# A change to a kernel

A Trainium2 kernel in raw Bass. Each change is traced through the code before it is run; then its result is given, and at the end why.

## The inputs

From the reference program:

~~~python
D_MODEL = 2048
BATCH = 1
SEQ = 256
DEPTH = 1
CHUNK = 64
HEAD_DIM = 128
N_HEADS_SB = 8
N_HEADS_CA = 8
W_SB = N_HEADS_SB * HEAD_DIM
W_CA = N_HEADS_CA * HEAD_DIM
LEFT_CHUNKS = 8
BAND = (LEFT_CHUNKS + 1) * CHUNK
REL_CLIP = 128
N_REL = REL_CLIP + CHUNK
Q_BLOCK = 128
D_FF = -(-8 * D_MODEL // (3 * 256)) * 256
D_PLE = 256
EPS = 1e-6
NEG = -1e30
IN_COLS = 3 * W_SB + 3 * W_CA + 2 * D_MODEL
DEPTH_2 = 2
N_MEM = 256
SC_WIDTH = 1024
SC_KERNEL = 3
SSD_HEADS = 32
SSD_HEAD_DIM = 64
SSD_WIDTH = SSD_HEADS * SSD_HEAD_DIM
SSD_STATE = 128
SSD_GROUPS = 4
SSD_CONV = 4
SSD_CHUNK = 128
SSD_CONV_DIM = SSD_WIDTH + 2 * SSD_GROUPS * SSD_STATE
DT_MIN = 0.001
DT_MAX = 0.1
MLA_HEADS = 16
MLA_Q_RANK = 768
MLA_KV_RANK = 512
MLA_NOPE = 128
MLA_ROPE = 64
MLA_V = 128
MLA_WIDTH = MLA_HEADS * MLA_V
ROPE_THETA = 10000.0
MEM_HEADS = 4
MEM_HEAD_DIM = 128
MEM_WIDTH = MEM_HEADS * MEM_HEAD_DIM
EVEN_IN = sum(EVEN_SPLITS)
EVEN_OUT = SC_WIDTH + SSD_WIDTH + MEM_WIDTH
def setup_inputs(seed=0):
    out = dict(first_inputs(seed))
    for name, value in second_inputs(seed + 1).items():
        if name != "x":
            out[name + "_2"] = value
    return out
def setup_inputs(seed=0):
    import zlib
    import numpy as np
    out = dict(_drawn_inputs(seed))
    spreads = {}
    factors = {'g_ple': 5.52,
     'mem_norm_w_2': 8.0,
     'ssd_conv_b_2': 6.653,
     'mem_k0_2': 3.869,
     'mem_v0_2': 3.078,
     'norm1_w_2': 6.241,
     'mla_q_norm_w_2': 8.0,
     'mla_kv_norm_w_2': 8.0,
     'mem_k1_2': 3.312}
    for name, (base, spread) in spreads.items():
        noise = np.random.default_rng([zlib.crc32(name.encode()), seed]).standard_normal(out[name].shape)
        drawn = base * np.exp(spread * noise) if base else spread * noise
        out[name] = __import__('jax').numpy.asarray(drawn.astype(out[name].dtype))
    for name, factor in factors.items():
        out[name] = (out[name] * factor).astype(out[name].dtype)
    return out
~~~

## The kernel

This version passes the check below. Parts that the changes do not touch are left out, as marked.

~~~python
from contextlib import ExitStack
import numpy as np
import concourse.bass as bass
from concourse import mybir
F32 = mybir.dt.float32
F32R = mybir.dt.float32r
I32 = mybir.dt.int32
ALU = mybir.AluOpType
ACT = mybir.ActivationFunctionType
AX = mybir.AxisListType
P = 128
TOK = 256
TH = TOK // P
D = 2048
NBW = 512
# ... lines 16 to 22 left out
HALF = 64
# ... lines 24 to 30 left out
L_SCALE = 192 ** -0.5
# ... lines 32 to 60 left out
def rows_of(ap, h):
    return ap.rearrange("p (b h n) -> p b h n", h=2, n=HALF)[:, :, h, :]
# ... lines 63 to 82 left out
def program(nc, io, ctx):
# ... lines 84 to 87 left out
    def sem(name):
        return ctx.enter_context(nc.semaphore(name))
# ... lines 90 to 96 left out
    END = WD + 88 * K
# ... lines 98 to 111 left out
    ident = place("ident", [P, P], F32, END + 20 * K)
# ... lines 113 to 121 left out
    qk_b = [place(f"qk_b{s}", [P, TOK // SQ, 2 * SQ], F32, at) for s, at in enumerate(HEAD_AT)]
    v_h = [place(f"v_h{s}", [P, TH, HD], F32, at + 2 * K) for s, at in enumerate(HEAD_AT)]
# ... lines 124 to 126 left out
    H3 = 3 * P
    kinds = ("sb", "ca")
    z = {k: place(f"z_{k}", [P, H3], F32, T0 + 10 * K + 1536 * n) for n, k in enumerate(kinds)}
    prob = {k: place(f"prob_{k}", [P, H3], F32, T0 + 13 * K + 1536 * n) for n, k in enumerate(kinds)}
    keep = place("keep", [P, H3], F32, T0 + 16 * K)
    drop = place("drop", [P, H3], F32, T0 + 18 * K)
    left = place("left", [P, H3], F32, T0 + 20 * K)
    p_t = [place(f"p_t{s}", [P, H3], F32, T0 + 22 * K + 1536 * s) for s in range(2)]
    sm = place("sm", [P, 8], F32, T0 + 29 * K)
    e_rows = place("e_rows", [8, H3], F32, T0 + 30 * K)
    bias = place("bias", [P, 8, H3], F32, T0 + 32 * K)
# ... lines 138 to 180 left out
    for n, at in enumerate((AT, WD + 60 * K)):
# ... lines 182 to 185 left out
    set_b = [[place(f"set{n}_b{x}", [P, TOK // SQ, P], F32, at[x]) for x in range(2)] for n, at in enumerate(SETS)]
    set_t = [[place(f"set{n}_t{x}", [P, 4, TOK], F32, at[2 + x]) for x in range(2)] for n, at in enumerate(SETS)]
# ... lines 188 to 193 left out
    (kr, cosn, sinn, ang, ang2, ang3, lz0, lz1, lp0, lp1, lpt0, lpt1) = row_of(
        WD + 73 * K, ("kr", [P, TH, 64], F32), ("cosn", [P, TH, 64], F32), ("sinn", [P, TH, 64], F32),
        ("ang", [P, TH, 64], F32), ("ang2", [P, TH, 64], F32), ("ang3", [P, TH, 64], F32),
        ("lz0", [P, H3], F32), ("lz1", [P, H3], F32), ("lp0", [P, H3], F32), ("lp1", [P, H3], F32),
        ("lpt0", [P, H3], F32), ("lpt1", [P, H3], F32))
    lz, lp, lpt = (lz0, lz1), (lp0, lp1), (lpt0, lpt1)
    kr_pad = place("kr_pad", [P, TH, 192], F32, WD + 76 * K)
    kr_t = place("kr_t", [P, 2, TOK], F32, END + 16 * K)
    lqk, q_b, lrope0 = row_of(
        XT + 3 * K, ("lqk", [P, 2, 2, TOK], F32), ("q_b", [P, TOK // SQ, 2 * SQ], F32), ("lrope0", [P, TH, P], F32))
    k_b = place("k_b", [P, TOK // SQ, 2 * SQ], F32, WD + 86 * K)
    lv = [place(f"lv{n}", [P, TH, HD], F32, XT + at * K) for n, at in enumerate((14, 10, 11))]
# ... lines 206 to 209 left out
    lr = (lr0, lr1)
    causal = place("causal", [P, H3], F32, END + 21 * K)
# ... lines 212 to 216 left out
    acc = [ctx.enter_context(nc.psum_tensor(f"acc{n}", [P, NBW], F32)) for n in range(4)]
    turn = [ctx.enter_context(nc.psum_tensor(f"turn{n}", [P, NBW], F32)) for n in range(2)]
    ps_s = ctx.enter_context(nc.psum_tensor("ps_s", [P, NBW], F32))
    ps_y = ctx.enter_context(nc.psum_tensor("ps_y", [P, NBW], F32))
# ... lines 221 to 301 left out
    l_rot, l_qr_ps, l_qk, l_qr, l_scores, l_z, l_max, l_exp, l_inv, l_pt_ps, l_pt, l_y_ps, l_y = (
# ... lines 303 to 320 left out
        n, at = divmod(b * units + k - RES_AT[stage][step], units)
# ... lines 322 to 328 left out
    def _(sp):
# ... lines 330 to 333 left out
        def load_mem_c(n):
            w = slice(2 * MEM_C[n][0], 2 * MEM_C[n][1])
# ... lines 336 to 355 left out
    def _(pool):
# ... lines 357 to 369 left out
        pool.memset(ident[:, :], 0.0).then_inc(zeroed, 1)
# ... lines 371 to 373 left out
        pool.affine_select(out=ident[:, :], in_=ident[:, :], compare_op=ALU.not_equal, fill=1.0, base=0,
# ... lines 375 to 387 left out
        for at in (0, TOK):
# ... lines 389 to 414 left out
        pool.dma_start(d_e[:, 0:H3], e_rows[:, :]).then_inc(bias_in, 16)
        pool.wait_ge(bias_in, 16)
        pool.dma_start(bass.AP(d_skew.tensor, 0, [[8 * 4 * P + 1, P], [4 * P, 8], [1, H3]]),
                       bass.AP(d_e.tensor, 0, [[0, P], [4 * P, 8], [1, H3]])).then_inc(bias_in, 16)
        pool.wait_ge(bias_in, 32)
        pool.dma_start(bias[:, :, 0:P], d_skew[:, :, TOK - 1:H3 - 1]).then_inc(bias_in, 16)
        pool.dma_start(bias[:, :, P:H3], d_skew[:, :, P - 1:H3 - 1]).then_inc(bias_in, 16)
        pool.wait_ge(bias_in, 64)
        pool.memset(bias[0:CHUNK, :, CHUNK:P], NEG).then_inc(bias_ready, 1)
        pool.memset(bias[0:CHUNK, :, H3 - CHUNK:H3], NEG).then_inc(bias_ready, 1)
# ... lines 425 to 598 left out
        for at in (0, TOK):
# ... lines 600 to 658 left out
                    pool.wait_ge(tile_moved[s], 16 * (STORED["ukv"] + 1 + 1))
                load_k(0)
                load_v(0)
                load_rope(1)
        all_stored(STORED["oout"])
        pool.wait_ge(m_yt_ps, 8)
        load_v(1)
        for j in range(1, 8):
            pool.wait_ge(l_qk, j)
            if j + 1 < 8:
                load_rope(j + 1)
            load_q(j)
            load_k(j)
            for J in (2 * j, 2 * j + 1):
                load_v(J)
        pool.wait_ge(l_tile, 4)
        pool.dma_start(fin[:, :], io["final_norm"].partition_broadcast(P)).then_inc(late_in, 16)
        pool.wait_ge(turn_lo, 2 * (TURN["oy"] + 3) + 2)
        for b in range(4):
            free = [] if b < 2 else [(sums_out, B0["oout"] + b + 1)]
            load_tile(halves(d_x4), At(b), b % 2, free)
        for t in range(TH):
            pool.wait_ge(mean_ready, 8 + t)
            pool.tensor_tensor(rstd[:, 14 + t:15 + t], mean[:, 14 + t:15 + t], expo[:, 0:1], ALU.pow)\
                .then_inc(rstd_ready, 1)
    @block.tensor
    def _(pe):
        def unit(u, src, chunk, bank, first, last, width=NBW):
            s = u.slot
            pe.wait_ge(hi_ready, u.times(1, 1))
            for c in range(UCH):
                w = slice(c * width, (c + 1) * width)
                for t in range(TH):
                    out = acc[2 * bank + t][:, 0:width]
                    for x in range(2):
                        nc.tensor.matmul(out, src[x][:, chunk + c, t * P:(t + 1) * P], w_hi[:, s, w],
                                         start=first and c == 0 and x == 0, stop=False)
            pe.wait_ge(lo_ready, u.times(1, 1 + RING))
            for c in range(UCH):
                w = slice(c * width, (c + 1) * width)
                for t in range(TH):
                    mm = nc.tensor.matmul(acc[2 * bank + t][:, 0:width], src[0][:, chunk + c, t * P:(t + 1) * P],
                                          w_lo[:, s, w], start=False, stop=last and c == UCH - 1)
            mm.then_inc(unit_used, 1)
        def last_units(u, src, chunk, bank):
            for t in range(TH):
                out = acc[2 * bank + t][:, :]
                for n in range(SPLIT_T):
                    if t == 0:
                        pe.wait_ge(lo_ready, u + n + 1 + RING)
                    for c in range(UCH):
                        w = slice(c * NBW, (c + 1) * NBW)
                        s = (u + n) % RING
                        k = (chunk + UCH * n) % 20 + c
                        a_hi = src[0][:, k, t * P:(t + 1) * P]
                        a_lo = src[1][:, k, t * P:(t + 1) * P]
                        nc.tensor.matmul(out, a_hi, w_hi[:, s, w], start=False, stop=False)
                        nc.tensor.matmul(out, a_hi, w_lo[:, s, w], start=False, stop=False)
# ... lines 717 to 727 stand in the diff
            pe.wait_ge(ready, value)
            for h in range(2):
                pe.wait_ge(turn_lo, n.times(2, h + 1))
                for c in range(2):
                    for t in range(TH):
                        at = (2 * h + c) * P
                        mm = nc.tensor.transpose(turn[h][:, (c * TH + t) * P:(c * TH + t + 1) * P],
                                                 src[:, t, at:at + P], ident[:, :])
                mm.then_inc(turned, 1)
        def source(turns, k):
            if k % 2 == 0:
                pe.wait_ge(turn_lo, 2 * (turns + k // 2) + 4)
        pe.sem_inc(unit_used, RING)
        pe.sem_inc(at_scores, 2)
        pe.sem_inc(at_y_ps, 2)
        pe.sem_inc(l_y_ps, 2)
        pe.sem_inc(turned, 16)
        pe.wait_ge(ones_ready, 1)
        for _ in range(AHEAD):
            nc.tensor.matmul(ps_s[:, 0:TOK], ones[:, 0:P], ones[:, :], start=True, stop=True)
        for b in range(4):
            pe.wait_ge(sums_out, B0["mem"] + b + 1)
            for k in range(8):
                pe.wait_ge(turn_lo, 2 * TURN["mem"] + 2 + k + 1)
                unit(At(U0["mem"] + 8 * b + k), mem_t, UCH * k, b % 2, k == 0, k == 7)
        pe.wait_ge(const_ready, 1)
        with pe.Fori(0, 6) as i:
            for b in range(2):
                pe.wait_ge(sums_out, blk("win", b, i).times(1, 1))
                for k in range(8):
                    source(TURN["x"], k)
                    unit(At(U0["win"] + 8 * b + k, i, 16), x_t, UCH * k, b, k == 0, k == 7)
        def attend(p, i):
            for j in range(4):
                J, m, s, kind = At(j, i, 4), At(j // 2, i, 2), j % 2, ("sb", "ca")[j % 2]
                if p == HEAD_AT_UNIT[j] + 1:
                    pe.wait_ge(at_qk, J.times(1, 2))
                    pe.wait_ge(at_z, J.times(1, 1))
                    q, k = qk_t[s][:, 0:TOK], qk_t[s][:, TOK:2 * TOK]
                    nc.tensor.matmul(ps_s[:, 0:P], q[:, 0:P], k[:, 0:P], start=True, stop=True)
                    nc.tensor.matmul(ps_s[:, P:H3], q[:, P:TOK], k, start=True, stop=True)\
                        .then_inc(at_scores, 1)
                if p == HEAD_AT_UNIT[j] + 5:
                    pe.wait_ge(at_prob[kind], m.times(1, 1))
                    pe.wait_ge(at_pt, J.times(1, 1))
                    turn_rows([prob[kind][:, c * P:(c + 1) * P] for c in range(3)]).then_inc(at_pt_ps, 1)
                if p == HEAD_AT_UNIT[j] + 6:
                    pe.wait_ge(at_pt, J.times(1, 2))
                    pe.wait_ge(at_y_lo, J.times(1, 1))
                    pe.wait_ge(at_loaded[j], At(0, i, 1).times(80, 80))
                    nc.tensor.matmul(ps_y[:, 0:TOK], v_h[j][:, 0, :], p_t[s][:, 0:TOK],
                                     start=True, stop=False)
                    nc.tensor.matmul(ps_y[:, P:TOK], v_h[j][:, 1, :], p_t[s][:, TOK:H3],
                                     start=False, stop=True).then_inc(at_y_ps, 1)
        for i in range(4):
            for b in range(2):
                pe.wait_ge(sums_out, blk("win", 12 + b, i).times(1, 1))
                for k in range(8):
# ... lines 786 to 794 left out
        for c in range(2):
            for t in range(TH):
                mm = nc.tensor.transpose(ps_s[:, (2 * c + t) * P:(2 * c + t + 1) * P],
                                         pl_row[:, t, c * P:(c + 1) * P], ident[:, :])
        mm.then_inc(pe_once, 1)
# ... lines 800 to 810 left out
        before = residual("mix", m_t, 8, TURN["mix"], TURN["ffn"], (sums_out, B0["mix"] + 3 + 3),
                          lambda: turn_tile(At(TURN["mix"] + 3), tile[0], tile_ready, 6))
# ... lines 813 to 820 left out
        def opening_pair(stage, src, turns, width=NBW):
            for q, (b, k) in enumerate(FIRST):
# ... lines 823 to 829 left out
        before = residual("ffo", ff_t, 22, TURN["ffo"], TURN["ple"], (sums_out, B0["ffo"] + 3 + 3), None)
# ... lines 831 to 834 left out
        before = residual("gate", x_t, 8, TURN["ple"], TURN["x3"], (tile_ready, 4 + 3 + 3), before)
        def mem_job(n, J, p):
            _, _, pr_, pt_, y_, th_, sm_ = mbuf[n]
            qkv_ = mqkv[n][J.k % len(mqkv[n])]
            if p == 1:
# ... lines 840 to 843 left out
                for t in range(TH):
                    mm = nc.tensor.matmul(ps_s[:, t * TOK:(t + 1) * TOK], set_t[n][0][:, j % 4, t * P:(t + 1) * P],
                                          set_t[n][1][:, j % 4, :], start=True, stop=True)
                mm.then_inc(m_scores, 1)
            if p == 4:
                pe.wait_ge(m_exp, J.times(1, 1))
                for k in range(2):
                    for t in range(TH):
                        mm = nc.tensor.transpose(turn[1][:, (2 * k + t) * P:(2 * k + t + 1) * P],
                                                 pr_[:, t * TOK + k * P:t * TOK + (k + 1) * P], ident[:, :])
                mm.then_inc(m_pt_ps, 1)
            if p == 5:
# ... lines 856 to 861 left out
                for t in range(TH):
                    for k in range(2):
                        mm = nc.tensor.matmul(ps_y[:, t * P:(t + 1) * P], pt_[:, (2 * k + t) * P:(2 * k + t + 1) * P],
                                              qkv_[:, 2, k, :], start=k == 0, stop=k == 1)
                mm.then_inc(m_y_ps, 1)
            if p == 7:
                pe.wait_ge(m_y, J.times(1, 1))
                for t in range(TH):
                    mm = nc.tensor.transpose(ps_y[:, TOK + t * P:TOK + (t + 1) * P], y_[:, t, :], ident[:, :])
                mm.then_inc(m_yt_ps, 1)
        def pair_of(stage, b0, i, per, units, src, chunk, beside=None, turns=None, before=None):
# ... lines 873 to 890 left out
        for c in range(16):
            w = slice(64 * c, 64 * c + 64)
            for x in range(2):
                mm = nc.tensor.matmul(ps_y[0:64, 0:TOK], w_hi[:, u.slot, w], x3_t[x][:, c, :],
                                      start=c == 0 and x == 0, stop=c == 15 and x == 1)
        mm.then_inc(unit_used, 1)
        def time_steps(p):
            if p == 1:
                pe.wait_ge(dt_v, 1)
                for t in range(TH):
                    for part in range(2):
                        mm = nc.tensor.matmul(ps_y[:, TOK + 32 * t:TOK + 32 * t + 32], dt_t[:, t * P:(t + 1) * P],
                                              ident[0:64, 32 * part:32 * part + 32], start=part == 0, stop=part == 1)
                mm.then_inc(pe_once, 1)
            if p == 5:
                pe.wait_ge(dt_v, 4)
                pe.wait_ge(mask_ready, 2)
                nc.tensor.matmul(ps_y[:, 64:128], tri[:, :], d_a[:, :], start=True, stop=True)
                nc.tensor.matmul(ps_y[:, 128:192], ones[:, 0:P], d_a[:, :], start=True, stop=True)\
                    .then_inc(pe_once, 1)
            if p == 7:
                pe.wait_ge(dt_v, 5)
                nc.tensor.transpose(ps_s[0:64, 0:P], acum[:, :], ident[:, :]).then_inc(pe_once, 1)
        pair_of("ez", 0, 0, 0, 8, x3_t, 0, time_steps)
        def ssd(p, g):
            n = At(g)
            if p == 7:
# ... lines 918 to 920 left out
                turn_rows([cv[:, c, t * P:(t + 1) * P] for t in range(TH) for c in range(4)]).then_inc(s_xt, 1)
                nc.tensor.transpose(ps_s[:, 0:P], cv[:, 4, 0:P], ident[:, :])
                for t in range(TH):
                    w = slice(t * P, (t + 1) * P)
                    mm = nc.tensor.matmul(ps_s[:, (1 + t) * P:(2 + t) * P], cv[:, 4, w], cv[:, 5, w],
                                          start=True, stop=True)
                mm.then_inc(s_cb, 1)
            if p == 10:
                pe.wait_ge(s_xde, n.times(1, 1))
                nc.tensor.matmul(ps_s[:, :], bm_t[:, :], xde[:, :], start=True, stop=True).then_inc(s_st, 1)
            if p == 12:
# ... lines 932 to 934 left out
                for t in range(TH):
                    for h in range(HG):
                        w = slice(h * SP_, (h + 1) * SP_)
                        for half in range(2):
                            r = slice(half * SP_, (half + 1) * SP_)
                            nc.tensor.matmul(turn[t][r, w], dec[:, t, h * P + half * SP_:h * P + (half + 1) * SP_],
                                             xdt[:, t, w], start=True, stop=True, tile_position=(0, half * SP_))
                pe.wait_ge(turn_lo, 2 * (TURN["sy"] + g) + 2)
                nc.tensor.matmul(ps_y[:, :], cv[:, 5, P:TOK], st[:, :], start=True, stop=True).then_inc(s_y, 1)
        def turn_group(p, n):
            for h in range(2):
                if p == (4 if n < 3 else 1) + 3 * h:
                    pe.wait_ge(s_tile, n + 1)
                    pe.wait_ge(turn_lo, 2 * (TURN["sy"] + n) + h + 2)
                    for c in range(2):
                        for t in range(TH):
                            at = (2 * h + c) * P
                            mm = nc.tensor.transpose(ps_y[:, (c * TH + t) * P:(c * TH + t + 1) * P],
                                                     yb[:, t, at:at + P], ident[:, :])
                    mm.then_inc(turned, 1)
# ... lines 955 to 960 left out
        for q, (b, k) in enumerate(EOUT_ORDER):
# ... lines 962 to 969 left out
            unit(At(U0["eout"] + q), z_t, UCH * k, (B0["eout"] + b) % 2, k == 0, k == 13)
        for b in range(2, 4):
            pe.wait_ge(sums_out, B0["eout"] + b + 1)
            for k in range(14):
                unit(At(U0["eout"] + 14 * b + k), z_t, UCH * k, (B0["eout"] + b) % 2, k == 0, k == 13)
        opening_pair("olow", x_t, TURN["x4"], OLW)
        pe.wait_ge(sums_out, B0["olow"] + 3)
        for k in range(8):
            unit(At(U0["olow"] + 16 + k), x_t, UCH * k, 0, k == 0, k == 7, OLW)
        def latents(h):
            if h == 0:
                pe.wait_ge(sums_out, B0["olow"] + 2 + 3)
            pe.wait_ge(lat_lo, h + 1)
            for c in range(2):
                for t in range(TH):
                    at = (2 * h + c) * P
                    mm = nc.tensor.transpose(turn[h % 2][:, (c * TH + t) * P:(c * TH + t + 1) * P],
                                             lat[:, t, at:at + P], ident[:, :])
            mm.then_inc(lat_ps, 1)
        def omem_beside(p):
            if p in (2, 4, 6, 8, 10):
                latents(p // 2 - 1)
            if p == 14:
                pe.wait_ge(r_kr, 1)
                for a in range(2):
                    at = 64 * (1 - a)
                    for t in range(TH):
                        mm = nc.tensor.transpose(ps_s[:, (a * TH + t) * P:(a * TH + t + 1) * P],
                                                 kr_pad[:, t, at:at + P], ident[:, :])
                mm.then_inc(pe_once, 1)
        pair_of("omem", 0, 0, 0, 8, x_t, 0, omem_beside)
        pe.wait_ge(lat_lo, 7)
        pe.wait_ge(act_once, 12)
        for b in range(6):
            n = B0["uq"] + b
            pe.wait_ge(sums_out, n + 1)
            for k in range(3):
                p = 3 * b + k
                for j in range(4):
                    mem_job(1, At(4 + j), p - 7 * j - 6)
                unit(At(U0["uq"] + p), lat_t, UCH * k, n % 2, k == 0, k == 2)
        for b in range(8):
            n = B0["ukv"] + b
            pe.wait_ge(sums_out, n + 1)
            for k in range(2):
                p = 2 * b + k
                for j in range(4):
                    mem_job(1, At(4 + j), 18 + p - 7 * j - 6)
                unit(At(U0["ukv"] + p), lat_t, 6 + UCH * k, n % 2, k == 0, k == 1)
        def latent_heads(p):
            if p == 0:
                mem_job(1, At(7), 7)
            for J in range(16):
                s, q = J % 2, p - 2 * J
                if q == 0 and J % 2 == 0:
                    pe.wait_ge(l_rot, J // 2 + 1)
                    pe.wait_ge(l_pt, J + 1)
                    for t in range(TH):
# ... lines 1028 to 1047 stand in the diff
                    pe.wait_ge(at_loaded[1 + J % 2], AT_LOADS + 16 * (J // 2 + 1))
                    v = lv[J % 3]
                    nc.tensor.matmul(ps_y[:, 0:P], lpt[s][:, 0:P], v[:, 0, :], start=True, stop=True)
                    nc.tensor.matmul(ps_y[:, P:TOK], lpt[s][:, P:TOK], v[:, 0, :],
                                     start=True, stop=False)
                    nc.tensor.matmul(ps_y[:, P:TOK], lpt[s][:, TOK:H3], v[:, 1, :],
                                     start=False, stop=True).then_inc(l_y_ps, 1)
            for n in range(3, 4):
                for h in range(2):
                    if p == GATED + 8 * n + 2 * h:
                        pe.wait_ge(l_tile, n + 1)
                        pe.wait_ge(turn_lo, 2 * (TURN["oy"] + n) + h + 2)
                        for c in range(2):
                            for t in range(TH):
                                at = n * NBW + (2 * h + c) * P
                                mm = nc.tensor.transpose(turn[0][:, (c * TH + t) * P:(c * TH + t + 1) * P],
                                                         ybuf[:, t, at:at + P], ident[:, :])
                        mm.then_inc(turned, 1)
        for b in range(4):
            n = B0["zc"] + b
            pe.wait_ge(sums_out, n + 1)
            for k in range(8):
                latent_heads(8 * b + k)
                unit(At(U0["zc"] + 8 * b + k), x_t, UCH * k, n % 2, k == 0, k == 7)
        pe.wait_ge(m_lo, 9)
        for b in range(4):
            n = B0["oout"] + b
            pe.wait_ge(sums_out, n + 1)
            for k in range(10 if b < 3 else 10 - SPLIT_T):
                if b == 0:
                    latent_heads(32 + k)
                    if k >= 2:
                        pe.wait_ge(turn_lo, 2 * TURN["oy"] + k - 1 + 2)
                unit(At(U0["oout"] + 10 * b + k), o_t, (16 + UCH * k) % 20, n % 2, k == 0, k == 9)
        last_units(U0["oout"] + 40 - SPLIT_T, o_t, 16 + UCH * (10 - SPLIT_T), (B0["oout"] + 3) % 2)
    @block.scalar
    def _(act):
        def split(u):
            act.wait_ge(raw_landed[u.slot], u.landed())
            act.wait_ge(unit_used, u.times(1, 1))
            nc.scalar.activation(w_hi[:, u.slot, :], raw[:, u.slot, :], ACT.Copy).then_inc(hi_ready, 1)
        def splits(stage, units, first, i, per, hook=None):
            for k in range(units):
                if hook:
                    hook(k)
                split(At(U0[stage] + first + k + LEAD, i, per))
        def summed(u):
            act.wait_ge(unit_used, u.times(1, 1 + RING))
        def high(n, dst, b, g=None):
            for h in range(2):
                act.wait_ge(turned, n.times(2, h + 1))
                if g is None:
                    at = dst[0][:, bass.ds(b.times(4, 2 * h), 2), :].rearrange("p c t -> p (c t)")
                    last = nc.scalar.activation(at, turn[h][:, :], ACT.Copy)
                else:
                    for c in range(2):
                        at = dst[0][:, bass.ds(b.times(4, 2 * h + c), 1), :].rearrange("p c t -> p (c t)")
                        last = nc.scalar.activation(at, turn[h][:, c * TOK:(c + 1) * TOK], ACT.Copy,
                                                    scale=gain[:, bass.ds(b.times(4, 2 * h + c + g), 1)])
                last.then_inc(turn_hi, 1)
        def high_blocks(n, src, dst, b, g=None):
# ... lines 1109 to 1137 left out
        def mem_high(k):
            for n, (first, _) in enumerate(MEM_C):
# ... lines 1140 to 1189 left out
        def attend(p, i):
            for j in range(4):
# ... lines 1192 to 1194 left out
                if p == HEAD_AT_UNIT[j] + 2 and kind == "ca":
                    act.wait_ge(at_max, m.times(1, 1))
                    for x, w in enumerate((slice(0, P), slice(P, H3))):
# ... lines 1198 to 1203 left out
                if p == HEAD_AT_UNIT[j] + 6:
                    act.wait_ge(at_y_ps, J.times(1, 3))
                    head = At(j // 2 + 8 * s, i, 2)
                    nc.scalar.activation(y_t[0][:, bass.ds(head.times(1), 1), :].rearrange("p c t -> p (c t)"),
                                         ps_y[:, 0:TOK], ACT.Copy).then_inc(at_y_hi, 1)
# ... lines 1209 to 1227 left out
        nc.scalar.activation(ple_t[0][:, :, :].rearrange("p c t -> p (c t)"), ps_s[:, :], ACT.Copy)\
            .then_inc(act_once, 1)
        def residual(stage, units, turns, dst, g, col, count, ready, before, gate=None):
# ... lines 1231 to 1266 left out
        before = residual("mix", 8, TURN["ffn"], x_t, 32, 16, 8, from_sums("mix"),
                          at_turn(lambda: high(At(TURN["mix"] + 3), m_t, At(3))))
# ... lines 1269 to 1290 left out
        before = residual("ffo", 22, TURN["ple"], x_t, 48, 24, 12, from_sums("ffo"),
                          lambda k: high_ffn(10, 0) if k == 8 else None)
# ... lines 1293 to 1308 left out
        before = residual("gate", 8, TURN["x3"], x3_t, 64, 40, 16, lambda b: (tile_ready, 4 + b + 3),
                          before, ple_gate)
        def scaled(u, bank, slot, stored, scale):
            summed(u)
            act.wait_ge(tile_moved[slot], stored)
            for t in range(TH):
                last = nc.scalar.activation(tile[slot][:, t, :], acc[2 * bank + t][:, :], ACT.Copy,
                                            scale=scale[:, t:t + 1])
            last.then_inc(sums_out, 1)
        def mem_job(n, J, p, dst, chunk):
            _, qk_, pr_, pt_, y_, th_, sm_ = mbuf[n]
            qkv_ = mqkv[n][J.k % len(mqkv[n])]
            if p == 2:
# ... lines 1322 to 1327 left out
                for t in range(TH):
                    last = nc.scalar.activation(pr_[:, t * TOK:(t + 1) * TOK], ps_s[:, t * TOK:(t + 1) * TOK],
# ... lines 1330 to 1332 left out
            if p == 7:
                act.wait_ge(m_yt_ps, J.times(1, 1))
                nc.scalar.activation(dst[0][:, bass.ds(chunk, 1), :].rearrange("p c t -> p (c t)"),
                                     ps_y[:, TOK:2 * TOK], ACT.Copy, scale=0.5).then_inc(m_hi, 1)
# ... lines 1337 to 1382 left out
        def ssd(p, g):
# ... lines 1384 to 1402 left out
            if p == 7:
                act.wait_ge(s_xt, n.times(1, 1))
                for h in range(2):
                    last = nc.scalar.activation(rows_of(xs[:, :, :].rearrange("p t n -> p (t n)"), h), turn[h][:, :],
                                                ACT.Copy)
                last.then_inc(s_xs, 1)
            if p == 10:
                act.wait_ge(s_st, n.times(1, 1))
                nc.scalar.activation(st[:, :], ps_s[:, :], ACT.Copy).then_inc(s_state, 1)
# ... lines 1412 to 1419 left out
        def high_group(p, n):
            for h in range(2):
                if p == (4 if n < 3 else 1) + 3 * h + 1:
                    act.wait_ge(turned, 2 * (TURN["sy"] + n) + h + 1)
                    for c in range(2):
                        ch = 4 * n + 2 * h + c
                        last = nc.scalar.activation(z_t[0][:, ch, :], ps_y[:, c * TOK:(c + 1) * TOK], ACT.Copy,
# ... lines 1427 to 1475 left out
        for b in range(3):
# ... lines 1477 to 1480 left out
            bank = (B0["olow"] + b) % 2
            for t in range(TH):
                last = nc.scalar.activation(lat[:, t, 448 * b:448 * (b + 1)], acc[2 * bank + t][:, 0:448],
# ... lines 1484 to 1492 left out
        for m, w in enumerate((slice(0, 768), slice(768, 1280))):
# ... lines 1494 to 1498 left out
        def omem_beside(p):
            if p in (2, 4, 6, 8, 10):
                h = p // 2 - 1
                act.wait_ge(lat_ps, h + 1)
                for c in range(2):
                    last = nc.scalar.activation(lat_t[0][:, 2 * h + c, :], turn[h % 2][:, c * TOK:(c + 1) * TOK],
                                                ACT.Copy, scale=gain[:, 112 + 2 * h + c:113 + 2 * h + c])
                last.then_inc(lat_hi, 1)
            if p == 14:
                act.wait_ge(pe_once, 7 - 2)
                nc.scalar.activation(kr_t[:, :, :].rearrange("p a t -> p (a t)"), ps_s[:, :], ACT.Copy).then_inc(act_once, 1)
# ... lines 1510 to 1529 left out
        def latent_heads(p):
            if p == 0:
                mem_job(1, At(7), 7, o_t, 19)
            for J in range(16):
                s, q = J % 2, p - 2 * J
                if q == 0:
                    if J % 2 == 0:
                        act.wait_ge(l_qr_ps, J // 2 + 1)
                        nc.scalar.activation(lr[J // 2 % 2][:, :], turn[1][:, 0:TOK], ACT.Copy).then_inc(l_qr, 1)
                if q == 1:
                    act.wait_ge(l_max, J + 1)
                    for x, w in enumerate((slice(0, P), slice(P, H3))):
                        last = nc.scalar.activation(lp[s][:, w], lz[s][:, w], ACT.Exp,
# ... lines 1543 to 1558 left out
            for n in range(3, 4):
                for h in range(2):
                    if p == GATED + 8 * n + 2 * h:
                        act.wait_ge(turned, 2 * (TURN["oy"] + n) + h + 1)
                        w = slice(4 * n + 2 * h, 4 * n + 2 * h + 2)
                        nc.scalar.activation(o_t[0][:, w, :].rearrange("p c t -> p (c t)"), turn[0][:, :],
                                             ACT.Copy).then_inc(turn_hi, 1)
        act.wait_ge(cc, 4)
        for n in range(4):
# ... lines 1568 to 1575 left out
            bank = (B0["zc"] + n) % 2
            for t in range(TH):
                nc.scalar.activation(tile[b][:, t, :], acc[2 * bank + t][:, :], ACT.Copy, scale=c4[:, t:t + 1])
                last = nc.scalar.activation(zgt[:, t, :], acc[2 * bank + t][:, :], ACT.Tanh,
# ... lines 1580 to 1601 left out
    def _(dve):
# ... lines 1603 to 1618 left out
        def low(n, dst, b, g=None):
            for h in range(2):
                dve.wait_ge(turn_hi, n.times(2, h + 1))
                if g is None:
                    w = bass.ds(b.times(4, 2 * h), 2)
                    last = nc.vector.tensor_tensor(
                        dst[1][:, w, :].rearrange("p c t -> p (c t)"), turn[h][:, :],
                        dst[0][:, w, :].rearrange("p c t -> p (c t)").bitcast(F32), ALU.subtract)
                else:
                    for c in range(2):
                        w = bass.ds(b.times(4, 2 * h + c), 1)
                        last = nc.vector.scalar_tensor_tensor(
                            out=dst[1][:, w, :].rearrange("p c t -> p (c t)"),
                            in0=turn[h][:, c * TOK:(c + 1) * TOK],
# ... lines 1633 to 1636 left out
        def turn_blocks(n, count, src, dst, landed=blocks_in):
# ... lines 1638 to 1641 left out
        def low_blocks(n, src, dst, b, g=None):
            dve.wait_ge(turn_hi, 2 * (n + 1))
            if g is None:
                w = slice(4 * b, 4 * b + 4)
# ... lines 1646 to 1679 left out
        dve.sem_inc(l_y, 1)
# ... lines 1681 to 1708 left out
        nc.vector.tensor_scalar(e_rows[:, P - 1 + N_REL:H3], ones[0:8, 0:H3 - N_REL - P + 1],
# ... lines 1710 to 1716 left out
        def attend(p, i):
            for j in range(4):
# ... lines 1719 to 1725 left out
                if p == HEAD_AT_UNIT[j] + 1:
# ... lines 1727 to 1731 left out
                    nc.vector.scalar_tensor_tensor(out=z[kind][:, :], in0=ps_s[:, 0:H3], scalar=SCALE,
                                                   in1=more, op0=ALU.mult, op1=ALU.add).then_inc(at_z, 1)
                    if kind == "ca":
                        dve.wait_ge(at_z, J.times(1, 2))
                        for x, w in enumerate((slice(0, P), slice(P, H3))):
# ... lines 1737 to 1739 left out
                if p == HEAD_AT_UNIT[j] + 2 and kind == "sb":
# ... lines 1741 to 1747 left out
                    nc.vector.tensor_tensor_scan(left[:, H3 - 1:P - 1:-1], ones[:, :],
                                                 drop[:, H3 - 1:P - 1:-1], 0.0,
# ... lines 1750 to 1753 left out
                if p == HEAD_AT_UNIT[j] + 3 and kind == "ca":
# ... lines 1755 to 1757 left out
                    for x, w in enumerate((slice(0, P), slice(P, H3))):
# ... lines 1759 to 1761 left out
                if p == HEAD_AT_UNIT[j] + 5:
                    dve.wait_ge(at_pt_ps, J.times(1, 1))
                    for h in range(2):
                        last = nc.vector.tensor_copy(rows_of(p_t[s][:, :], h), turn[h][:, 0:H3 // 2])
                    last.then_inc(at_pt, 1)
                if p == HEAD_AT_UNIT[j] + 6:
                    dve.wait_ge(at_y_hi, J.times(1, 1))
                    w = bass.ds(At(j // 2 + 8 * s, i, 2).times(1), 1)
                    nc.vector.tensor_tensor(
                        y_t[1][:, w, :].rearrange("p c t -> p (c t)"), ps_y[:, 0:TOK],
# ... lines 1772 to 1802 left out
        nc.vector.tensor_tensor(ple_t[1][:, :, :].rearrange("p c t -> p (c t)"), ps_s[:, :],
                                ple_t[0][:, :, :].rearrange("p c t -> p (c t)").bitcast(F32),
                                ALU.subtract).then_inc(ple_lo, 1)
        def residual(stage, units, turns, dst, g, add, before, norm_of=None):
# ... lines 1807 to 1842 left out
        before = residual("mix", 8, TURN["ffn"], x_t, 32, add_to("mix", 8),
                          at_turn(lambda: low(At(TURN["mix"] + 3), m_t, At(3))))
# ... lines 1845 to 1879 left out
        before = residual("ffo", 22, TURN["ple"], x_t, 48, add_to("ffo", 22), lambda k: next_ffn(k, 10, 0))
# ... lines 1881 to 1902 left out
        before = residual("gate", 8, TURN["x3"], x3_t, 64, ple_add, before, (3, 24, 16))
        def mem_job(n, J, p, dst, chunk):
            _, qk_, pr_, pt_, y_, th_, sm_ = mbuf[n]
            qkv_ = mqkv[n][J.k % len(mqkv[n])]
            if p == 1:
                dve.wait_ge(m_scores, J.times(1, 1))
                nc.vector.tensor_reduce(sm_[:, 0:2], ps_s[:, :].rearrange("p (t n) -> p t n", t=TH), AX.X,
# ... lines 1910 to 1918 left out
            if p == 4:
                dve.wait_ge(m_pt_ps, J.times(1, 1))
                nc.vector.tensor_copy(pt_[:, :], turn[1][:, :]).then_inc(m_pt, 1)
            if p == 5:
# ... lines 1923 to 1925 left out
                for t in range(TH):
                    last = nc.vector.scalar_tensor_tensor(out=y_[:, t, :], in0=ps_y[:, t * P:(t + 1) * P],
# ... lines 1928 to 1930 left out
            if p == 7:
                dve.wait_ge(m_hi, J.times(1, 1))
                nc.vector.scalar_tensor_tensor(
                    out=dst[1][:, bass.ds(chunk, 1), :].rearrange("p c t -> p (c t)"),
                    in0=ps_y[:, TOK:2 * TOK], scalar=0.5,
# ... lines 1936 to 1976 left out
        def time_steps(p):
            if p == 0:
                summed(At(U0["dt"]))
                nc.vector.tensor_copy(dt_t[:, :], ps_y[0:64, 0:TOK]).then_inc(dt_v, 1)
            if p == 2:
                dve.wait_ge(pe_once, 2)
                dve.wait_ge(cc, 3)
                for t in range(TH):
                    w = slice(32 * t, 32 * t + 32)
                    last = nc.vector.scalar_tensor_tensor(out=dtz[:, w], in0=ps_y[:, TOK + 32 * t:TOK + 32 * t + 32],
# ... lines 1987 to 1989 left out
            if p == 4:
# ... lines 1991 to 1994 left out
                for t in range(TH):
                    w = slice(32 * t, 32 * t + 32)
# ... lines 1997 to 1999 left out
            if p == 5:
                dve.wait_ge(pe_once, 3)
                nc.vector.tensor_copy(acum[:, :], ps_y[:, 64:128]).then_inc(dt_v, 1)
                dve.wait_ge(dt_v, 5)
                nc.vector.tensor_tensor(d_end[:, :], ps_y[:, 128:160], acum[:, 0:32], ALU.subtract)\
                    .then_inc(dt_v, 1)
            if p == 7:
                dve.wait_ge(pe_once, 4)
                nc.vector.tensor_copy(ac_t[:, :], ps_s[0:64, 0:P]).then_inc(dt_v, 1)
# ... lines 2009 to 2022 left out
        def ssd(p, g):
# ... lines 2024 to 2037 left out
            if p == 7:
                dve.wait_ge(s_cb, n.times(1, 1))
                nc.vector.tensor_copy(bm_t[:, :], ps_s[:, 0:P])
                for t in range(TH):
                    last = nc.vector.tensor_tensor(cbm[:, t, :], ps_s[:, (1 + t) * P:(2 + t) * P], tri[:, :],
# ... lines 2043 to 2070 left out
            if p == 12:
                dve.wait_ge(s_y, n.times(1, 1))
                dve.wait_ge(s_xd, n.times(1, 1))
                for t in range(TH):
                    nc.vector.tensor_tensor(yb[:, t, :], turn[t][:, :], xs[:, t, :], ALU.add)
                nc.vector.tensor_tensor(xdt[:, 1, :].rearrange("p (h d) -> p h d", h=HG),
                                        ps_y[:, :].rearrange("p (h d) -> p h d", h=HG),
# ... lines 2078 to 2094 left out
        def low_group(p, n):
            for h in range(2):
                if p == (4 if n < 3 else 1) + 3 * h + 1:
                    dve.wait_ge(turn_hi, 2 * (TURN["sy"] + n) + h + 1)
                    for c in range(2):
                        ch = 4 * n + 2 * h + c
                        last = nc.vector.scalar_tensor_tensor(
                            out=z_t[1][:, ch, :], in0=ps_y[:, c * TOK:(c + 1) * TOK], scalar=gain[:, 96 + ch:97 + ch],
# ... lines 2103 to 2115 left out
        def short(k, j):
# ... lines 2117 to 2152 left out
            if k == 9 * j + 13:
                dve.wait_ge(c_hi, j + 1)
                w = slice(20 + 4 * j, 24 + 4 * j)
# ... lines 2156 to 2158 left out
        def eout_add(b):
            dve.wait_ge(xin_landed[b % 2], 16 * (LOADED["eout"] + b // 2 + 1))
            dve.wait_ge(tile_moved[b % 2], 16 * (STORED["eout"] + b // 2 + 1))
            bank = (B0["eout"] + b) % 2
            for t in range(TH):
                last = nc.vector.scalar_tensor_tensor(out=tile[b % 2][:, t, :], in0=xin[b % 2][:, t, :],
                                                      scalar=rstd[:, 8 + t:9 + t], in1=acc[2 * bank + t][:, :],
# ... lines 2166 to 2174 left out
        for q, (b, k) in enumerate(EOUT_ORDER):
# ... lines 2176 to 2186 left out
        def tables(k):
# ... lines 2188 to 2209 left out
            if k == 2:
                for m, part_ in enumerate(TWO_PI):
# ... lines 2212 to 2239 left out
        nc.vector.memset(kr_pad[:, :, P:192], 0.0)
        nc.vector.tensor_tensor(kr_pad[:, :, 64:P], kr[:, :, :], ang2[:, :, :], ALU.add).then_inc(r_kr, 1)
        nc.vector.tensor_scalar(scal[:, :], rstd[:, 12:14], 0.5, None, ALU.mult).then_inc(cc, 1)
        dve.wait_ge(act_once, 11)
        for m, width in enumerate((768, 512)):
            nc.vector.tensor_scalar(mean[:, 16 + 2 * m:18 + 2 * m], stat[:, 56 + 2 * m:58 + 2 * m],
                                    1.0 / width, EPS, ALU.mult, ALU.add).then_inc(lat_ms, 1)
        def omem_beside(p):
            if p in (2, 4, 6, 8, 10):
                h = p // 2 - 1
                dve.wait_ge(lat_hi, h + 1)
                for c in range(2):
                    last = nc.vector.scalar_tensor_tensor(
                        out=lat_t[1][:, 2 * h + c, :], in0=turn[h % 2][:, c * TOK:(c + 1) * TOK],
                        scalar=gain[:, 112 + 2 * h + c:113 + 2 * h + c],
                        in1=lat_t[0][:, 2 * h + c, :].bitcast(F32), op0=ALU.mult, op1=ALU.subtract)
                last.then_inc(lat_lo, 1)
        def last_beside(p):
            omem_beside(p)
            if p == 15:
                turn_set(1)
        splits("omem", 16, 0, 0, 0, last_beside)
        for p in range(18):
            for j in range(4):
                mem_job(1, At(4 + j), p - 7 * j - 6, o_t, 16 + j)
            split(At(U0["uq"] + p + LEAD))
        def turn_pair(j):
            dve.wait_ge(at_loaded[0], AT_LOADS + 128 * (j + 1))
            for x, src in enumerate((q_b, k_b)):
                last = nc.vector.transpose(lqk[:, :, x, :].rearrange("p s (a i) -> p s a i", i=SQ),
                                           src[:, :, :].rearrange("p a (s i) -> p s a i", s=2))
            last.then_inc(l_qk, 1)
        def rotate(j):
            q_ = lrope[j % 2][:, :, :].rearrange("p t (a d) -> p t a d", a=2)
            swap = rswap[:, :, :].rearrange("p t (a d) -> p t a d", a=2)
            sin_, cos_ = (x[:, :, :].unsqueeze(2).to_broadcast([P, TH, 2, 64]) for x in (sinn, cosn))
            dve.wait_ge(at_loaded[3], AT_LOADS + 16 * (j + 1))
            for h in range(2):
                w, o = slice(32 * h, 32 * h + 32), slice(32 * (1 - h), 32 * (2 - h))
                last = nc.vector.tensor_tensor(swap[:, :, :, w], q_[:, :, :, o], sin_[:, :, :, w], ALU.mult)
            last.then_inc(l_rp, 1)
            dve.wait_ge(l_rp, 2 * j + 1)
            nc.vector.tensor_tensor(q_, q_, cos_, ALU.mult).then_inc(l_rp, 1)
            dve.wait_ge(l_rp, 2 * j + 2)
            nc.vector.tensor_tensor(q_, q_, swap, ALU.add).then_inc(l_rot, 1)
        for p in range(16):
            for j in range(4):
                mem_job(1, At(4 + j), 18 + p - 7 * j - 6, o_t, 16 + j)
            if p == 13:
                rotate(0)
            if p == 14:
                turn_pair(0)
            split(At(U0["ukv"] + p + LEAD))
        def latent_heads(p):
            if p == 0:
                mem_job(1, At(7), 7, o_t, 19)
            for J in range(16):
                s, q = J % 2, p - 2 * J
# ... lines 2298 to 2304 stand in the diff
                        last = nc.vector.tensor_reduce(sums[:, x:x + 1], lz[s][:, w], AX.X, ALU.max, negate=True)
                    last.then_inc(l_max, 1)
                if q == 2:
                    dve.wait_ge(l_exp, J + 1)
                    nc.vector.reciprocal(sums[:, 4:6], sums[:, 2:4]).then_inc(l_inv, 1)
# ... lines 2310 to 2316 stand in the diff
                    dve.wait_ge(l_inv, J + 1)
                    for t in range(TH):
                        y_ = ybuf[:, t, J // 4 * NBW:(J // 4 + 1) * NBW].rearrange("p (b c i) -> p b c i", b=4, i=SQ)
                        y_ = y_[:, :, J % 4, :] if J < 12 else ybuf[:, t, J * P:(J + 1) * P]
                        z_ = ps_y[:, t * P:(t + 1) * P]
                        last = nc.vector.tensor_scalar(y_, z_.rearrange("p (b i) -> p b i", i=SQ) if J < 12 else z_,
                                                       sums[:, 4 + t:5 + t], None, ALU.mult)
                    last.then_inc(l_y, 1)
            if p % 4 == 3 and (p + 1) // 4 < 8:
                rotate((p + 1) // 4)
                turn_pair((p + 1) // 4)
            for n in range(4):
                if p == GATED + 8 * n - 2:
                    dve.wait_ge(l_y, 4 * n + 5)
                    dve.wait_ge(l_zs, n + 1)
                    y_ = ybuf[:, :, n * NBW:(n + 1) * NBW]
                    nc.vector.scalar_tensor_tensor(out=y_, in0=tile[n % 2][:, :, :], scalar=0.5, in1=y_,
                                                   op0=ALU.mult, op1=ALU.mult).then_inc(l_tile, 1)
                if n < 3 and p == GATED + 8 * n + 4:
                    turn_blocks(TURN["oy"] + n, OUT_MOVES * (n + 1), o_b, o_r, heads_in)
                if n < 3 and p == GATED + 8 * n + 7:
                    low_blocks(TURN["oy"] + n, o_r, o_t, n)
                for h in range(2):
                    if n == 3 and p == GATED + 8 * n + 2 * h:
                        dve.wait_ge(turn_hi, 2 * (TURN["oy"] + n) + h + 1)
                        w = slice(4 * n + 2 * h, 4 * n + 2 * h + 2)
                        nc.vector.tensor_tensor(o_t[1][:, w, :].rearrange("p c t -> p (c t)"), turn[0][:, :],
                                                o_t[0][:, w, :].rearrange("p c t -> p (c t)").bitcast(F32),
                                                ALU.subtract).then_inc(turn_lo, 1)
        dve.wait_ge(mask_ready, 7)
        for n in range(4):
            splits("zc", 8, 8 * n, 0, 0, lambda k: latent_heads(8 * n + k))
            dve.wait_ge(sums_out, B0["zc"] + n + 3)
            nc.vector.scalar_tensor_tensor(out=tile[n % 2][:, :, :], in0=zgt[:, :, :], scalar=1.0,
                                           in1=tile[n % 2][:, :, :], op0=ALU.add, op1=ALU.mult).then_inc(l_zs, 1)
        def weighted(b, k):
            if k == 6:
                dve.wait_ge(squared, 29 + b)
                if b == 0:
                    dve.wait_ge(late_in, 48)
                nc.vector.tensor_tensor(res[:, b, :, :], res[:, b, :, :],
                                        fin[:, b * NBW:(b + 1) * NBW].unsqueeze(1).to_broadcast([P, TH, NBW]),
                                        ALU.mult).then_inc(fin_mul, 1)
        def oout_beside(b, k):
            if b == 0:
                latent_heads(32 + k)
            else:
                weighted(b - 1, k)
        def oout_add(b, t):
            bank = (B0["oout"] + b) % 2
            return nc.vector.tensor_tensor(natural(res[:, b, t, :]), natural(acc[2 * bank + t][:, :]),
                                           regrouped(xin[b % 2][:, t, :], b < BY_DVE["eout"]), ALU.add)
        for b in range(4):
            splits("oout", 10 if b < 3 else 10 - LEAD, 10 * b, 0, 0, lambda k: oout_beside(b, k))
            dve.wait_ge(xin_landed[b % 2], 16 * (LOADED["oout"] + b // 2 + 1))
            if b < 3:
                summed(At(U0["oout"] + 10 * b + 9))
                for t in range(TH):
# ... lines 2375 to 2460 left out
~~~

## The check

Each version is built for the chip and then run in the instruction-level simulator with its race detector on. The run must end, and the outputs must be finite and agree with the reference within bounds. A version can fail by a data race, a semaphore race, a deadlock, NaN or inf, wrong values, a read of memory that it has not written, or a refusal by the build. The simulator fills memory that was never written with NaN and refuses most reads of bytes that still belong to an earlier tile. The race detector takes semaphore waits and drains, with what follows from them, as order. Queue order serves between TensorE's matmuls and transposes, except in the row-tile case below; on another engine it does not order a compute instruction's write after an earlier compute instruction's read, whatever the distance. It also counts as data races, when nothing orders them, two engines on one PSUM bank and 32-partition quadrant, reads included; two matmuls from different row tiles of one tiling mode into one bank and quadrant; and two Pool instructions in which different Q7 cores both read or both write the same 16 partitions, the cores being counted from each operand's start partition. A wait on an engine's compute instruction covers its earlier compute instructions. Most reads of SBUF or PSUM bytes last written under another tensor's name are refused, padding included.

## Change 1, to the kernel above

~~~diff
--- before.py
+++ after.py
@@ -717,11 +717,11 @@
                         mm = nc.tensor.matmul(out, a_lo, w_hi[:, s, w], start=False,
                                               stop=n == SPLIT_T - 1 and c == UCH - 1)
                 mm.then_inc(unit_used, SPLIT_T // TH)
-        def turn_rows(blocks):
+        def turn_rows(blocks, banks=turn):
             for n, src in enumerate(blocks):
                 for h in range(2):
                     r = slice(HALF * h, HALF * (h + 1))
-                    mm = nc.tensor.transpose(turn[h][:, HALF * n:HALF * (n + 1)], src[r, :], ident[r, r],
+                    mm = nc.tensor.transpose(banks[h][:, HALF * n:HALF * (n + 1)], src[r, :], ident[r, r],
                                              tile_position=(HALF * h, 0))
             return mm
         def turn_tile(n, src, ready, value):
@@ -1028,20 +1028,25 @@
                         mm = nc.tensor.transpose(turn[1][:, t * P:(t + 1) * P], lrope[J // 2 % 2][:, t, :],
                                                  ident[:, :])
                     mm.then_inc(l_qr_ps, 1)
-                if q == 1:
+                if q == 1 and J % 2 == 0:
                     pe.wait_ge(l_qk, J // 2 + 1)
                     pe.wait_ge(l_qr, J // 2 + 1)
                     pe.wait_ge(l_z, J + 1)
-                    q_n, k_n, q_r = lqk[:, s, 0, :], lqk[:, s, 1, :], lr[J // 2 % 2]
-                    for out, qw, kw in ((ps_s[:, 0:P], slice(0, P), slice(0, P)),
-                                        (ps_s[:, P:H3], slice(P, TOK), slice(0, TOK))):
-                        nc.tensor.matmul(out, q_n[:, qw], k_n[:, kw], start=True, stop=False)
-                        mm = nc.tensor.matmul(out, q_r[:, qw], kr_t[:, s, kw], start=False, stop=True)
-                    mm.then_inc(l_scores, 1)
+                    q_r = lr[J // 2 % 2]
+                    parts = ((slice(0, P), slice(0, P), slice(0, P)), (slice(P, H3), slice(P, TOK), slice(0, TOK)))
+                    for at, qw, kw in parts:
+                        for e, bank in enumerate((ps_s, turn[0])):
+                            nc.tensor.matmul(bank[:, at], lqk[:, e, 0, qw], lqk[:, e, 1, kw], start=True, stop=False)
+                        for e, bank in enumerate((ps_s, turn[0])):
+                            r = slice(HALF * e, HALF * (e + 1))
+                            mm = nc.tensor.matmul(bank[:, at], q_r[r, qw], kr_t[r, e, kw], start=False, stop=True,
+                                                  tile_position=(HALF * e, 0))
+                    mm.then_inc(l_scores, 2)
                 if q == 3:
                     pe.wait_ge(l_exp, J + 1)
                     pe.wait_ge(l_qr, min((J + 1) // 2 + 1, 8))
-                    turn_rows([lp[s][:, c * P:(c + 1) * P] for c in range(3)]).then_inc(l_pt_ps, 1)
+                    turn_rows([lp[s][:, c * P:(c + 1) * P] for c in range(3)], (turn[1][:, :], ps_y[:, TOK:]))\
+                        .then_inc(l_pt_ps, 1)
                 if q == 4:
                     pe.wait_ge(l_pt, J + 3)
                     pe.wait_ge(l_y, J + 1)
@@ -2298,7 +2303,7 @@
                 sums = lsm[:, 8 * s:8 * s + 8]
                 if q == 1:
                     dve.wait_ge(l_scores, J + 1)
-                    nc.vector.scalar_tensor_tensor(out=lz[s][:, :], in0=ps_s[:, 0:H3], scalar=L_SCALE,
+                    nc.vector.scalar_tensor_tensor(out=lz[s][:, :], in0=(ps_s, turn[0])[s][:, 0:H3], scalar=L_SCALE,
                                                    in1=causal[:, :], op0=ALU.mult, op1=ALU.add).then_inc(l_z, 1)
                     dve.wait_ge(l_z, J + 2)
                     for x, w in enumerate((slice(0, P), slice(P, H3))):
@@ -2310,7 +2315,7 @@
                 if q == 3:
                     dve.wait_ge(l_pt_ps, J + 1)
                     for h in range(2):
-                        last = nc.vector.tensor_copy(rows_of(lpt[s][:, :], h), turn[h][:, 0:H3 // 2])
+                        last = nc.vector.tensor_copy(rows_of(lpt[s][:, :], h), (turn[1], ps_y)[h][:, TOK * h:TOK * h + H3 // 2])
                     last.then_inc(l_pt, 1)
                 if q == 4:
                     dve.wait_ge(l_y_ps, J + 3)
~~~

### Trace

1. The hunks in order.
- `turn_rows` gains `banks=turn`; `attend` and `ssd` calls keep `turn[0]`, `turn[1]`.
- PE, `q == 1`: runs for even J only, computes heads J and J+1 into `ps_s` and `turn[0]`, uses 64-row tiles of `lr` and `kr_t`, and raises `l_scores` by 2.
- PE, `q == 3`: the transposed probabilities go to `turn[1][:, 0:192]` and `ps_y[:, 256:448]`.
- DVE, `q == 1`: reads `ps_s` or `turn[0]` by s.
- DVE, `q == 3`: copies from `turn[1][:, 0:192]` and `ps_y[:, 256:448]`.

2. Is the paired score arithmetic right? `kr_pad` holds kr in columns 64:128 and zeros in 128:192. For `a = 0`, `at = 64`, so rows 0:64 of `kr_t[:, 0]` hold kr. For `a = 1`, `at = 0`, so rows 64:128 of `kr_t[:, 1]` hold kr. The slices `kr_t[r, e, kw]` and `q_r[r, qw]` with `r = slice(HALF * e, ...)` take just those rows. The dropped rows multiplied zeros (e = 0), or rows 0:64 of `kr_t[:, 1]`, which are the columns 0:64 of `kr_pad`; who fills those is left out, but the old code needed them to be zero to keep the other head out. Sums stay the same.

3. Do accumulation groups clear one another? In each bank, columns 0:128 start and finish before columns 128:384 start. The PSUM page of the Trainium skill says a `first_mm` clears bits of the whole bank, not data; the earlier group is already complete. The two banks are separate. In the paired scores, row tile 0 goes only to `ps_s` and row tile 64 only to `turn[0]`, so their two row tiles share no bank. Both closed by `enumerate((ps_s, turn[0]))`.

4. Do the semaphore counts hold? For J = 0, p = 1, `l_scores` rises by 2. DVE waits `l_scores, 1` at p = 1 and `l_scores, 2` at p = 3; both are met by the one increment. At p = 5 the PE handles J = 2 and total 4 serves waits 3 and 4. At p = 29 J = 14 gives 16. The PE's `l_z, J + 1` at J = 2 is 3; DVE itself waits `l_z, J + 2` after writing head J, so the count starts at 1 and 3 means heads 0 and 1 are done. The bank of head 1 in `turn[0]` is therefore read before it is overwritten. No deadlock appears: besides `l_z` for the previous pair, the paired scores need only `l_qk` and `l_qr` of that same pair.

5. Does anything else touch `turn[0]` while head J+1 waits there? The `turn_rows` call now avoids it. The n = 3 gated transposes write `turn[0]` after `pe.wait_ge(l_tile, n + 1)`, and DVE raises that tile after `l_y, 17`, which needs head 15 finished, hence its score read too. The `latents` use is earlier and closed by `lat_lo, 7`. `turn[0]` is sound.

6. Is `turn[1]` sound? The rope transpose of even J waits `l_pt, J + 1`. Since `q == 4` waits `l_pt, J + 3` for head J's own copy, the count starts at 2, so `J + 1` means heads up to J-2 are copied. The next `turn_rows` into it is head J-1 at p = 2J+1, after `l_qr, (J)//2 + 1`, so ACT has copied the rope rows out. Closed.

7. Next, `ps_y`, now serving two purposes. Its low half takes the y matmuls at `q == 4`; its high half takes the transposes at `q == 3`. Both halves lie in the same 2 KiB bank and the same quadrants. The PSUM page says that accesses by two engines collide per bank and quadrant even at disjoint columns.

Run the PE by hand. At p = 3: `turn_rows` of head 0. At p = 4: y of head 0 after `l_pt, 3` and `l_y, 1`, raising `l_y_ps`; then the rope transpose of J = 2, then unit 4. At p = 5: `turn_rows` of head 1, writing `ps_y[:, 256:448]`.

DVE: at step 3 it copies head 0's rows, then reads head 1's scores and raises `l_max` to 2; at the step's end come `rotate(1)` and `turn_pair(1)`. At step 4 it waits `l_y_ps` for head 0 and runs `tensor_scalar` with `z_ = ps_y[:, t * P:(t + 1) * P]`, then `last.then_inc(l_y, 1)`.

Question: does anything hold the PE's p = 5 transposes until DVE's step 4 read has finished?

8. Test each PE wait between y of head 0 and `turn_rows` of head 1.
- `l_rot, 2` comes from `rotate(1)`, DVE step 3, before the y read.
- `l_pt, 3` is head 0's copy, DVE step 3, also before.
- `l_exp, 2` comes from ACT, which waits `l_max, 2`, DVE step 3, also before.
- `l_qr, 2` comes from ACT after `l_qr_ps, 2`, raised by the PE itself at p = 4.
- Unit 4 waits `hi_ready` and `lo_ready`. DVE's `splits` calls the hook and then splits unit `k + LEAD`, so unit 4's low half is issued at DVE step 4 - LEAD. The value of `LEAD` is left out, but `10 - LEAD` in the last block shows the splits run ahead, so this covers steps before 4 only.
- `sums_out` is awaited only at block starts, p = 0, 8, 16, 24.

The wait that would cover the read, `l_y, J + 1`, stands in `q == 4`, at p = 6 for head 1: `pe.wait_ge(l_y, J + 1)` comes after the transposes. ACT lines 1543 to 1558 are left out and are not guessed at; in the printed lines no ACT step awaits `l_y`.

9. Is it the same in the middle? For J = 7 the transposes are at p = 17, and y of head 6 was issued at p = 16. `l_exp, 8` rests on `l_max` of head 7, DVE step 15; the y read of head 6 is in DVE step 16. `l_qr, 5` again rests on ACT and PE. The last, J = 15, p = 33, has y of head 14 at p = 32 and the same gap. The old code was safe because `turn` was separate from `ps_y`, and the y bank was rewritten only after `l_y`.

10. The remaining directions on `ps_y`. DVE's copy of head J's high half precedes y of head J by `l_pt, J + 3`. The `mem_job` reads at p = 0 precede the first transposes at p = 3, as DVE's `l_max` 1 follows its step 0 read, and ACT's `l_exp` 1 follows its own. Operands are legal: 64-row slices at partitions 0 and 64, fp32 PSUM, one PSUM input per DVE instruction.

11. Weighing: score pairing, counts, `turn[0]` and `turn[1]` hold. The one fault is the bank conflict: PE transposes of head J into `ps_y[:, TOK:]` are unordered with DVE's read of head J-1's y in the same bank, from J = 1 on. The values would still come out right in most schedules, as the columns are disjoint, so the race detector is what should object. The forecast is a data race on `ps_y`.

Verdict before the run: it fails with a data race (chance of passing: 7 in 100).

### Result

The version failed with a data race.

~~~text
PsumBankConflict: PSUM bank conflict (core 0): DVE READ(ps_y) and the earlier PE WRITE(ps_y) both use PSUM bank 7, partitions 0-31, and nothing orders them: the earlier instruction is PE instruction #10818 and engine DVE is only synchronized with PE instructions through #10798.
Prior Instruction I-11214 :  PE Matmult out=[dt.float32@ps_y_set+384:[[512, 128], [1, 64]]] in=[dt.float32@ident_71_set+8256:[[128, 64], [1, 64]], dt.float32@lp1_200_set+24832:[[384, 64], [1, 128]]] start_tensor_calc=True stop_tensor_calc=True is_transpose=True tile_size=(64, 128) tile_position=(64, 0)  update:S[l_pt_ps]++1
Current Instruction I-18063 : DVE TensorScalarPtr wait:S[l_inv]>=1 out=[dt.float32@ybuf_190_set:[[4096, 128], [128, 4], [1, 32]]] in=[dt.float32@ps_y_set:[[512, 128], [1, 128]], dt.float32@lsm_215_set+4:[[16, 128], [1, 1]]] op0=AluOpType.mult reverse0=False op1=AluOpType.bypass reverse1=False apply_transpose=False is_tensor_scalar_addr=False is_scalar_tensor_tensor=False is_tensor_tensor_scan=False negate_second_output=False 
~~~

## Trying a fix

Step 8 found this. PE #10818, I-11214, transposes `lp1` for head 1 into `ps_y`+384; DVE I-18063, with `l_inv` at 1, reads head 0's y from the same bank 7. DVE is synchronized only through PE #10798. The transposes need `l_y` for the preceding head.

~~~diff
--- before.py
+++ after.py
@@ -1046,4 +1046,5 @@
                     pe.wait_ge(l_exp, J + 1)
                     pe.wait_ge(l_qr, min((J + 1) // 2 + 1, 8))
+                    pe.wait_ge(l_y, J + 1)
                     turn_rows([lp[s][:, c * P:(c + 1) * P] for c in range(3)], (turn[1][:, :], ps_y[:, TOK:]))\
                         .then_inc(l_pt_ps, 1)
~~~

`l_y` starts at 1, so `J + 1` before head J's transposes means head J-1 has been read. The PE raised that head's `l_y_ps` one step earlier, and DVE reads it in step 2J + 2, before the PE's step 2J + 3, so no circular wait appears, block boundaries included. DVE's copies are covered by `l_exp` and `l_pt`. The remaining risk is a hidden conflict resting on left-out lines, or a refusal of the mixed row tiles. Chance of passing: 86 in 100.

The patched version passed the check.

The pass confirms that `l_y` for head J-1 orders its y read before head J's transposes, without a deadlock; it was not run on a chip. The patch cures the fault and keeps the paired scores and the new banks. It gives up the overlap of those transposes with that y read. The `l_y` wait at `q == 4` is now redundant. The printed lines show no other place to mend.

## Why change 1 failed

The check's rule decides it, with the PSUM page of the Trainium skill behind it: two engines may not use one bank and quadrant unordered, disjoint columns included. Before the change the transposes went to `turn`, and the y bank was rewritten only after `l_y`. A chip would be harmed if the two coincide: the page gives `PSUM_COLLISION`, status 1004 and mostly wrong read data (not run here).

The trace in hindsight. The forecast was right. Steps 7 and 8 decided it, naming head 1's transposes against head 0's y read, the very pair reported; `l_pt` from 2, `l_z` and `l_y` from 1 recount.

Step 8 is false in "`sums_out` is awaited only at block starts, p = 0, 8, 16, 24": the `oout` block also waits at p = 32. That wait precedes y of head 14, so the gap at J = 15 stays. Step 11 is false for a chip in "The values would still come out right in most schedules, as the columns are disjoint": the PSUM page gives wrong reads, measured at disjoint columns, when the two accesses coincide.

Step 8 rested on the left-out `LEAD`, and on ACT lines left out; the result settles that neither orders the reported pair. Step 2 compared the sums with the old ones through left-out lines that fill `kr_pad` columns 0:64. The new scores do not read the rows that come from them, and the patched version's pass bears the new scores out.

To carry over. When a PSUM output moves into the spare half of another tile's bank, check that the new writes are ordered with every other engine's earlier reads and writes of that bank in the same quadrants, whatever the columns, by a wait that stands before the writes at their new place in the loop.
